# A change to a kernel

A Trainium2 kernel in Tile. Each change is traced through the code before it is run; then its result is given, and at the end why.

## The inputs

From the reference program:

~~~python
D_MODEL = 1024
BATCH = 1
SEQ = 512
DEPTH = 2
DEC_BATCH = 1
DEC_SEQ = 256
PAST_LEN = 128
HEAD_DIM = 64
A_WIDTH = D_MODEL // 2
A_HEADS = A_WIDTH // HEAD_DIM
B_WIDTH = D_MODEL - A_WIDTH
IN_AB = 3 * A_WIDTH + 3 * B_WIDTH
DILATED_BRANCHES = ((128, 1), (512, 4), (2048, 16))
CONV_WIDTH = 3
ROPE_THETA = 500000.0
ROPE_DIM = HEAD_DIM // 4
RWKV_HEAD = 64
RWKV_HEADS = D_MODEL // RWKV_HEAD
DECAY_LORA = 64
AAA_LORA = 64
GATE_LORA = 128
GN_EPS = 64e-5
N_MEM = 256
CA_HEADS = 4
CA_HEAD_DIM = D_MODEL // CA_HEADS
FF_RAW = -(-8 * D_MODEL // 3)
D_FF = -(-FF_RAW // 256) * 256
N_EVEN = (DEPTH + 1) // 2
N_ODD = DEPTH // 2
RMS_EPS = 1e-6
NEG_INF = -1e30
kernel_name = 'hybrid_dilated_conv_rwkv7_encoder'
~~~

The reference program's inputs, by name, type and shape:

~~~text
x_prompt: float32 [1, 512, 1024]
x_sample: float32 [1, 256, 1024]
mem_prompt: float32 [1, 256, 1024]
mem_sample: float32 [1, 256, 1024]
norm_mix: float32 [2, 1024]
norm_cross: float32 [2, 1024]
norm_mem: float32 [2, 1024]
norm_ffn: float32 [2, 1024]
norm_final: float32 [1024]
ab_w_in: float32 [1, 1024, 3072]
ab_w_out: float32 [1, 1024, 1024]
ab_conv: float32 [1, 3, 512]
rw_mu: float32 [1, 6, 1024]
rw_wr: float32 [1, 1024, 1024]
rw_wk: float32 [1, 1024, 1024]
rw_wv: float32 [1, 1024, 1024]
rw_wo: float32 [1, 1024, 1024]
rw_w0: float32 [1, 2, 1024]
rw_w1: float32 [1, 2, 1024, 64]
rw_w2: float32 [1, 2, 64, 1024]
rw_a0: float32 [1, 2, 1024]
rw_a1: float32 [1, 2, 1024, 64]
rw_a2: float32 [1, 2, 64, 1024]
rw_g1: float32 [1, 1024, 128]
rw_g2: float32 [1, 128, 1024]
rw_kk: float32 [1, 1024]
rw_ka: float32 [1, 1024]
rw_rk: float32 [1, 16, 64]
rw_lnx_w: float32 [1, 1024]
rw_lnx_b: float32 [1, 1024]
ca_wq: float32 [2, 1024, 1024]
ca_wkv: float32 [2, 1024, 2048]
ca_wo: float32 [2, 1024, 1024]
ffn_wgu: float32 [2, 1024, 5632]
ffn_wdown: float32 [2, 2816, 1024]
~~~

## The kernel

This version passes the check below. Parts that the changes do not touch are left out, as marked.

~~~python
import copy
import itertools
from contextlib import ExitStack, contextmanager
import concourse.bass as bass
import concourse.tile as tile
from concourse import mybir
from concourse.masks import make_identity
F32 = mybir.dt.float32
F32R = mybir.dt.float32r
I32 = mybir.dt.int32
AF = mybir.ActivationFunctionType
OP = mybir.AluOpType
AX = mybir.AxisListType
PSUM = bass.MemoryType.PSUM
D = 1024
KT = 8
SP, SS = 512, 256
T = SP + SS
SEQS = ((0, SP), (SP, T))
# ... lines 20 to 28 left out
class Net:
# ... lines 30 to 35 left out
        self.W, self.seqs = T, SEQS
        self.slots, self.wide = None, False
# ... lines 38 to 40 left out
    def big(self, name):
        pool, n = self.bigs
        tag, n = ("t", n) if self.slots else ("i", self.small) if name in ("xi", "kvr", "e", "tab") else ("t", n)
        return pool.tile([128, self.W], F32, name=name, tag=tag, bufs=n)
    def at(self, n):
        f = copy.copy(self)
        f.W, f.seqs = n, ((0, n),)
        return f
# ... lines 49 to 54 left out
    def open_x(self, side="right"):
        self.res = self.tc.tile_pool(name="res", bufs=1, side=side, reuse_waits="tile")
# ... lines 57 to 59 left out
    def save_x(self, to, q):
        s0, s1 = SEQS[q]
        for m in range(KT):
            self.nc.sync.dma_start(to[q][m], self.x[m][:, s0:s1])
    def of(self, q):
        s0, s1 = SEQS[q]
# ... lines 66 to 68 left out
    def normed_of(self, q):
        s0, s1 = SEQS[q]
# ... lines 71 to 75 left out
    def open_dense(self, small=3):
        self.dn = ExitStack()
        pool = lambda name, bufs=1, **kw: self.dn.enter_context(self.tc.tile_pool(name=name, bufs=bufs, reuse_waits="tile", **kw))
        self.wp = pool("wp", 2)
        self.xsp = pool("xsp")
        self.nrm = pool("nrm")
        self.bigs, self.small = (pool("bigs"), NBIG), small
        self.open_psum()
    def open_psum(self):
        self.pd = ExitStack()
        pool = lambda name, bufs: self.pd.enter_context(self.tc.tile_pool(name=name, bufs=bufs, space=PSUM, reuse_waits="tile"))
# ... lines 87 to 92 left out
    def phase(self, name="ph"):
        with self.tc.tile_pool(name=name, bufs=1, reuse_waits="tile") as p:
# ... lines 95 to 97 left out
    def consts(self):
        nc, a = self.nc, self.a
        self.ident = self.cst.tile([128, 128], F32, name="ident")
# ... lines 101 to 113 left out
    def p(self, name, i, m):
        c = self.col[name] + i * 8 + m
        return self.par[:, c:c + 1]
# ... lines 117 to 144 left out
    def square(self, m, x, acc=None, quick=False):
        nc = self.nc
        if m == 0:
            acc = self.nrm.tile([128, self.W], F32, name="acc", bufs=1)
            nc.scalar.activation(acc, x, AF.Square)
        else:
            sq = self.big("sq")
# ... lines 152 to 156 left out
    def rstd(self, acc, spread=True):
        nc, n = self.nc, self.W // 128
        ps = self.sm(8)
        acc = acc if type(acc) is tuple else (acc,)
# ... lines 161 to 175 left out
        return self.slots.tile([128, 514], F32, name="f" + n, bufs=8)
    def split(self, src, g=None, tag="xs", bufs=16):
        nc = self.nc
        hi, lo = self.pair(tag, bufs)
        if g is None:
            nc.scalar.copy(hi, src)
            nc.vector.tensor_sub(lo, src, hi.bitcast(F32))
        else:
            nc.scalar.activation(hi, src, AF.Copy, scale=g)
            nc.vector.scalar_tensor_tensor(lo, src, g, hi.bitcast(F32), op0=OP.mult, op1=OP.subtract)
        return hi, lo
    def norm_in(self, name, l):
        out, ps = [], None
# ... lines 189 to 196 left out
    def wcols(self, w, r0, nk, c0, n, keep=None):
# ... lines 198 to 203 left out
        W = min(n, 2048 // nk // 128 * 128 if nk > 1 else 512)
        cw = min(W, 1024 // max(2, nk) // 128 * 128)
        for g0 in range(c0, c0 + n, W):
            g = min(W, c0 + n - g0)
            raw = self.wp.tile([128, nk, W], F32, name="wraw", bufs=2)
            nc.sync.dma_start(raw[:, :, :g], w[r0:r0 + nk * 128, g0:g0 + g].rearrange("(k p) c -> p k c", p=128))
            for j in range(0, g, cw):
                m = min(cw, g - j)
                parts = []
                for k0 in range(0, nk, -(-nk // 2)):
                    k1 = min(nk, k0 - (-nk // 2))
                    hi = self.wp.tile([128, k1 - k0, cw], F32R, name="whi", bufs=4)
                    lo = self.wp.tile([128, k1 - k0, cw], F32R, name="wlo", bufs=4)
# ... lines 217 to 219 left out
                for i in range(0, m, 128):
                    if keep:
                        low = self.kept((*keep, (g0 + j + i) // 128), nk)
# ... lines 223 to 225 left out
    def wtiles(self, seq):
        nc = self.nc
        pool = self.slots or self.ph
        def load():
            for parts, nk, *scale in seq:
                for k0 in range(0, nk, 4):
                    n = min(4, nk - k0)
                    raw = (self.slot("a")[:, :512].rearrange("p (k c) -> p k c", c=128) if self.wide else
                           pool.tile([128, 4, 128], F32, name="traw", bufs=2))
# ... lines 235 to 242 left out
                    hi = pool.tile([128, 4, 128], F32R, name="thi", bufs=3)
                    lo = pool.tile([128, 4, 128], F32R, name="tlo", bufs=3)
# ... lines 245 to 257 left out
        ps = [self.pmm.tile([128, self.W], F32, name="mm") for _ in ws]
# ... lines 259 to 262 left out
    def mm(self, ps, w, xs, start=True, stop=True):
        for _ in self.mms(ps, w, xs, start, stop):
# ... lines 265 to 269 left out
    def mms(self, ps, w, xs, start=True, stop=True):
        nc = self.nc
        n = len(xs) if type(xs) is list else KT
        for k in range(n):
            xh, xl = xs[k] if type(xs) is list else next(xs)
# ... lines 275 to 281 left out
    def ffn(self, l, given=None, groups=((0, 8), (8, 16), (16, 22)), keep=None, outs=None):
# ... lines 283 to 285 left out
        low = ("gu",) if given else None
# ... lines 287 to 290 left out
        else:
            xs, acc = self.norm_in("norm_ffn", l)
# ... lines 293 to 329 left out
    def ffn_down(self, l, h0, hid, low=None):
# ... lines 331 to 335 left out
    def ffn_small(self, l, x, hid, part, h):
# ... lines 337 to 339 left out
        xs, acc = self.norm_in("norm_ffn", l)
# ... lines 341 to 353 left out
        for h0 in range(h, NH, 4):
            h1 = min(h0 + 4, NH)
            for j in range(h0, h1):
# ... lines 357 to 369 left out
                hi, lo = hid[j - h0]
# ... lines 371 to 378 left out
    def mem_norm(self):
        nc, acc = self.nc, None
        src = [self.a["mem"][128 * m:128 * m + 128] for m in range(KT)]
        for m in range(KT):
            t = self.big("mst")
            nc.sync.dma_start(t, src[m])
            acc = self.square(m, t, acc)
# ... lines 386 to 395 left out
    def mem_kv(self, l):
        nc, a = self.nc, self.a
        kvd = self.kvd[l]
        hl = []
        for m in range(KT):
            t = self.slots.tile([128, 512], F32, name="traw", bufs=2) if self.slots else self.big("mst")
# ... lines 402 to 418 left out
    def ca(self, l, kv):
        nc, a = self.nc, self.a
        KV = {}
        def load(h):
            for m in (2 * h, 2 * h + 1):
                for i, n in ((m, "K"), (KT + m, "V")):
                    t = self.at(512).big("kvr")
                    nc.sync.dma_start(t, self.kvd[l][i])
                    hl = [kv.tile([128, 512], F32R, name=n + s, bufs=2 if n == "K" else 3) for s in "hl"]
# ... lines 428 to 431 left out
        xs, acc = self.norm_in("norm_cross", l)
# ... lines 433 to 444 left out
        def attend(h, st):
            q = st["q"]
            pT = [self.ph.tile([128, 2, T], F32R, name="pT" + s, bufs=1) for s in "hl"]
            def turn(p, t2):
# ... lines 449 to 452 left out
                hi, lo = cut(pT, slice(None), slice(t2 * 256, t2 * 256 + 256))
# ... lines 454 to 507 left out
    def mixer0_tables(self, pool):
# ... lines 509 to 513 left out
        ts = [self.at(512).big("tab") for _ in range(3)]
# ... lines 515 to 532 left out
    def mixer0(self):
# ... lines 534 to 537 left out
        ps = None
# ... lines 539 to 560 left out
        def proj(col, scale=1.0):
# ... lines 562 to 583 left out
        def keys(p, o):
            z = rotary(proj(512 + p * 128))
            hi = [self.ph.tile([128, T], F32R, name="qk", bufs=12) for _ in heads]
            lo = [self.ph.tile([128, T], F32R, name="qk", bufs=12) for _ in heads]
# ... lines 588 to 602 left out
        def turned(o):
            v = o["v"]
            V = o["V"] = [self.ph.tile([128, 6, 128], F32R, name="V" + s, bufs=1) for s in "hl"]
            for h in range(2):
# ... lines 607 to 609 left out
                hi, lo = cut(V, slice(3 * h, 3 * h + 3))
                nc.scalar.copy(hi, ps)
                nc.vector.tensor_sub(lo, ps, hi.bitcast(F32))
        def attend(p, o):
            q, k = o["q"], o["k"]
            py = self.pmm.tile([128, T], F32, name="py", bufs=1)
            def turn(e, pT, hs, s0, t, n):
# ... lines 617 to 619 left out
                hi, lo = cut(pT, slice(0, n // 128), slice(t % 2 * 128, t % 2 * 128 + 128))
# ... lines 621 to 656 left out
        def conv(p, o):
# ... lines 658 to 664 left out
            for s0, s1 in SEQS:
                for j, x, y in ((0, 0, 1), (2, 1, 0)):
                    to = h[:, s0 + y:s1 - x]
# ... lines 668 to 671 left out
        def out(p, o):
            wa = self.wcols(w_out, p * 128, 1, 0, D)
# ... lines 674 to 682 left out
        part = lambda f, p: f(p, st[p])
# ... lines 684 to 689 left out
        weave((part(keys, 0), 2))
        weave((part(values, 0), 1))
# ... lines 692 to 695 left out
        weave((attends(), 52), (itertools.chain(*dense), 70), (mem_norm, 32, 12))
        weave((part(out, 3), 4))
# ... lines 698 to 700 left out
    def mixer1_tables(self, c):
        nc = self.nc
        self.tri = c.tile([128, 2, 128], F32, name="tri2")
        with self.tc.tile_pool(name="tri", bufs=1) as t:
# ... lines 705 to 707 left out
            for d in range(2):
                for r in range(2):
                    for q in range(2):
                        strict = q == d
                        nc.vector.tensor_scalar(tri[64 * r:64 * r + 64, d, 64 * q:64 * q + 64],
                                                v[64 * r:64 * r + 64, 64 * q:64 * q + 64],
                                                float(64 * (q - r) + strict), None, op0=OP.is_ge)
            nc.vector.tensor_copy(self.tri[:, 0, :], tri[:, 0, :])
            nc.vector.tensor_copy(self.tri[:, 1, 64:128], tri[:, 1, 64:128])
            nc.vector.tensor_copy(self.tri[:, 1, 0:64][:, ::-1], tri[:, 1, 0:64])
        self.gmu = c.tile([128, 2, 48], F32, name="gmu")
# ... lines 719 to 728 stand in the diff
        self.lane = c.tile([128, 2], F32, name="lanes")
        nc.vector.tensor_reduce(self.lane[:, 0:1], self.id32[:, 0:16], axis=AX.X, op=OP.add)
        nc.vector.tensor_reduce(self.lane[:, 1:2], self.id32[:, 16:32], axis=AX.X, op=OP.add)
        self.head0 = c.tile([128, 8, 64], mybir.dt.bfloat16, name="head0")
        nc.vector.memset(self.head0, 1.0)
# ... lines 734 to 736 left out
        nc.vector.tensor_scalar(self.ka[:, 0, :], self.par[:, k0:k0 + 8], 0.5, None, op0=OP.mult)
        nc.vector.tensor_scalar(self.ka[:, 1, :], self.par[:, k0:k0 + 8], -0.5, 1.0, op0=OP.mult, op1=OP.add)
        self.half = c.tile([128, 4, 8], F32, name="half")
        for i, nm in enumerate(("rw_w0", "rw_a0")):
            k0 = self.col[nm]
            nc.vector.tensor_scalar(self.half[:, 2 * i:2 * i + 2, :].rearrange("p a b -> p (a b)"),
                                    self.par[:, k0:k0 + 16], 0.5, None, op0=OP.mult)
    def rwkv_in(self, x, save, L):
# ... lines 745 to 753 left out
        def shift(m):
# ... lines 755 to 758 left out
            else:
                z = self.ph.tile([128, n + 2], F32, name=f"xn{m}")
# ... lines 761 to 763 left out
            nc.vector.scalar_tensor_tensor(z[:, 1:n + 1], s, self.p("norm_mix", 1, m), rstd, op0=OP.mult, op1=OP.mult)
            nc.gpsimd.tensor_add(x[m], z[:, 0:n], z[:, 2:n + 2])
        def mixed(i, tag="xs", bufs=16):
            for m in range(KT):
                if not xn[m]:
                    shift(m)
                t = self.big("xi")
                nc.scalar.activation(t, xn[m][:, 1:n + 1], AF.Copy, scale=self.mu[:, 0, 8 * i + m:8 * i + m + 1])
                nc.vector.scalar_tensor_tensor(t, x[m], self.mu[:, 1, 8 * i + m:8 * i + m + 1], t, op0=OP.mult, op1=OP.add)
                yield self.split(t, tag=tag, bufs=bufs)
        if self.slots:
            nxt, r = [], []
            for _ in self.small_low(x, L, mixed(FULL[0][1]), r, nxt):
# ... lines 777 to 779 left out
            return
        lora = self.wtiles([([w[0], w[1]] if len(w.shape) == 3 else [w], KT)
                            for w in (a[w][0] for w in ("rw_g1", "rw_w1", "rw_a1"))])
        def low(i):
            ps = self.pmm.tile([128, n], F32, name="mm")
# ... lines 785 to 791 stand in the diff
            ps = [(self.pmm.tile([128, n], F32, name="mm"), wc) for wc in itertools.islice(wcs, 3)]
            xs = []
            for m, xm in enumerate(mixed(i)):
                xs.append(xm)
                for t, wc in ps:
                    for _ in self.mms(t, wc[m:m + 1], [xm], m == 0, m == KT - 1):
                        pass
                yield
            for m in range(KT):
# ... lines 801 to 805 left out
                z = self.big("pt")
                nc.scalar.copy(z, t)
                nc.sync.dma_start(save[c, m], z)
                yield
        lows = itertools.chain(*[low(i) for i in LOW])
        fulls = [full(c, i) for c, i in FULL]
        p = -(-8 // PIECE[n])
        for _ in take(fulls[0], KT + 3):
            pass
        for _ in take(lows, p):
            pass
        weave((fulls[0], 3 + 5 * p), (lows, 2 * p))
        for g in fulls[1:]:
            yield from g
    def low_end(self, i, to, ps):
        nc = self.nc
        if LOW[i] == "a":
            nc.scalar.copy(to, ps)
        else:
            nc.scalar.activation(to, ps, AF.Tanh, scale=0.5 if LOW[i] == "g" else 1.0)
        if LOW[i] == "g":
            nc.vector.tensor_scalar(to, to, 0.5, 0.5, op0=OP.mult, op1=OP.add)
    def small_low(self, x, L, mix, rstd, nxt):
        nc, n = self.nc, PIECE[self.W]
        xs, sq = [], None
        for m in range(KT):
            xs.append(self.split(x[m]))
            sq = self.square(m, x[m], sq, True)
        yield
        w1 = [self.a[f"rw_{LOW[i]}1"][0] for i in LOW]
        w1 = [[w[0], w[1]] if len(w.shape) == 3 else [w] for w in w1]
        ws = self.wtiles([([p[512 * r:512 * r + 512] for p in w], 4, self.gmu[:, h, KT * i + 4 * r:KT * i + 4 * r + 4])
                          for i, w in zip(LOW, w1) for r in range(2) for h in range(2)])
        for j, i in enumerate(LOW):
            if j == len(LOW) - 1:
                t = self.big("x")
                nc.gpsimd.tensor_copy(t, x[KT - 1])
                x[KT - 1] = t
            ps = [self.pmm.tile([128, self.W], F32, name="mm") for _ in range(2)]
            for r in range(0, KT, 4):
                wr = [[next(ws) for _ in range(4)] for _ in ps]
                for k in range(0, 4, n):
                    for t, w4 in zip(ps, wr):
                        for q in range(k, k + n):
                            self.mm(t, w4[q:q + 1], xs[r + q:r + q + 1], r + q == 0, r + q == KT - 1)
# ... lines 851 to 857 stand in the diff
                rstd.append(self.rstd(sq))
                yield
            nc.gpsimd.tensor_mul(b, b, rstd[0])
            nc.gpsimd.tensor_mul(t, t, rstd[0])
# ... lines 862 to 867 stand in the diff
        for j, (c, i) in enumerate(FULL):
            xs, nxt = nxt, []
            it = mixed(FULL[j + 1][1]) if j + 1 < len(FULL) else iter(())
            w = a["rw_w" + c][0]
# ... lines 872 to 874 left out
            def out(m, ps):
                z = self.big("pt")
                nc.scalar.copy(z, ps)
# ... lines 878 to 883 left out
            pss = [self.pmm.tile([128, self.W], F32, name="mm") for _ in last]
            for r in range(0, KT, 4):
                wr = [[next(ws) for _ in range(4)] for _ in last]
                for k in range(0, 4, n):
                    for m, ps, w4 in zip(last, pss, wr):
                        for q in range(k, k + n):
                            for _ in self.mms(ps, w4[q:q + 1], xs[r + q:r + q + 1], r + q == 0, r + q == KT - 1):
# ... lines 891 to 896 left out
    def rwkv_out(self, z, x):
        nc = self.nc
        zs = []
        for s in z:
            t = self.big("zt")
            nc.sync.dma_start(t, s)
            zs.append(self.split(t))
        yield
        for m, w in enumerate(self.wcols(self.a["rw_wo"][0], 0, 8, 0, D)):
            ps = self.pmm.tile([128, self.W], F32, name="mm")
            yield from self.mms(ps, w, zs)
            t = self.big("xt")
# ... lines 909 to 912 left out
    def rwkv_out_part(self, k0, zs, x):
        for m, w in enumerate(self.wcols(self.a["rw_wo"][0], 128 * k0, len(zs), 0, D)):
            ps = self.pmm.tile([128, self.W], F32, name="mm")
            for _ in self.mms(ps, w, zs):
                pass
            self.nc.vector.tensor_add(x[m], x[m], ps)
    def head_rsqrt(self, sq, eps, scale, clamp, big, pool):
# ... lines 920 to 926 stand in the diff
        if clamp is None:
            nc.vector.tensor_scalar(w[:, :8], f, scale, eps, op0=OP.mult, op1=OP.add)
        else:
            nc.vector.tensor_scalar(w[:, :8], f, clamp, None, op0=OP.max)
        y = self.rsqrt_of(w, 8)
        bc = big("bc2").rearrange("p (t h c) -> p t h c", t=4, h=2)
        nc.scalar.copy(bc, y[:, :8].rearrange("p (t h) -> p t h", h=2).unsqueeze(3).to_broadcast([128, 4, 2, 64]))
        out = pool.tile([128, 512], F32, name="e")
# ... lines 935 to 941 stand in the diff
        units = [(0, [(p, slice(0, 512))]) for p in range(8)]
        units += [(1, [(p, slice(0, 256)), (p + 1, slice(256, 512))]) for p in range(0, 8, 2)]
        last, tc = [None], self.tc
        steps = ([(s, s, 0, s, 7 - s) for s in range(8)],
                 [(4 * c + s, 4 - 4 * c + s, c, s, 3 - s) for s in range(4) for c in range(2)])
        NG = 4
        t6 = lambda name: ph.tile([128, 8 * 65], F32, name=name, tag="t", bufs=6)[:, :W]
        tt = lambda name: self.tl.tile([128, W], F32, name=name, tag="tt", bufs=3)
        c8 = lambda t: t.rearrange("p (c t) -> p c t", c=NC_)
        flat = lambda t: t.rearrange("p a t -> p (a t)")
        lohi = [slice(0, 64), slice(64, 128)]
        quart = lambda d, i: slice(64 * d + 32 * i, 64 * d + 32 * i + 32)
        rc = lambda c: slice(W - c.stop, W - c.start)
        X_ = [ph.tile([128, 16, 128], F32, name=f"Xinv{i}") for i in range(2)]
        XL = ph.tile([128, 16, 32], F32, name="XL0")
        for X in X_:
            nc.vector.memset(X, 0.0)
        S_ = [ph.tile([128, 2, 128], F32, name=f"S{i}") for i in range(4)]
        for S in S_:
            nc.vector.memset(S, 0.0)
# ... lines 962 to 983 stand in the diff
            sq = t6("kksq")
            nc.scalar.activation(sq, kk, AF.Square)
            yield
            AR = []
            BK = []
# ... lines 989 to 999 stand in the diff
                return th
            for d in range(2):
                rv = (lambda t: t[:, ::-1]) if d else (lambda t: t)
                sg = second(0, d)
                nc.scalar.activation(sg, sg, AF.Copy, scale=0.5, bias=0.5)
                cu = t6("cu")
                nc.vector.tensor_tensor_scan(cu, self.head0.rearrange("p c t -> p (c t)"), sg, 0.0, OP.mult, OP.add)
                yield
                E = ph.tile([128, NC_ * 65], F32, name="E", tag="t", bufs=6).rearrange("p (c t) -> p c t", c=NC_)
                nc.gpsimd.memset(E[:, :, 0:1], 1.0)
                nc.scalar.activation(E[:, :, 1:65], c8(cu), AF.Exp, scale=-KAPPA)
                Ei = cu
                nc.scalar.activation(Ei, cu, AF.Exp, scale=KAPPA)
                nc.gpsimd.tensor_copy(dec[:, 8 * d:8 * d + 8], E[:, :, 64])
                if d == 0:
                    nkk = kk
                    rn = self.head_rsqrt(sq, 0.0, 1.0, 1e-24, t6, self.pp)
                    nc.vector.scalar_tensor_tensor(nkk, kk, -1.0, rn, op0=OP.mult, op1=OP.mult)
                yield
                bk = ph.tile([128, NC_, 2, 64], F32, name=f"bk{d}", bufs=3 - d)
                ar = ph.tile([128, NC_, 2, 64], F32, name=f"ar{d}", bufs=3 - d)
                AR.append(ar)
                nc.gpsimd.tensor_mul(ar[:, :, d, :], c8(rv(nkk)), E[:, :, 0:64])
                to = ar[:, :, 1 - d, :]
                nc.gpsimd.tensor_mul(to[:, :, ::-1] if d else to, c8(rv(r)), E[:, :, 1:65])
                th = second(1, d)
                yield
                ka = t6("kka")
                nc.vector.scalar_tensor_tensor(ka, th, 1.0, rv(nkk), op0=OP.add, op1=OP.mult)
                nc.vector.scalar_tensor_tensor(bk[:, :, d, :], c8(ka), -0.5, c8(Ei), op0=OP.mult, op1=OP.mult)
                for p, c in parts:
                    to = th[:, rc(c) if d else c]
                    nc.scalar.activation(to, to, AF.Identity, scale=self.ka[:, 0, p:p + 1], bias=self.ka[:, 1, p:p + 1])
                yield
                nc.gpsimd.tensor_mul(th, th, rv(k))
                nc.vector.tensor_mul(bk[:, :, 1 - d, :], c8(th), c8(Ei))
                if d == 0:
                    ks = th
                else:
                    nc.gpsimd.tensor_add(ks, ks, th[:, ::-1])
# ... lines 1040 to 1052 stand in the diff
            o["G"] = []
            AR, BK = o["AR"], o["BK"]
            o["X"] = X_[u % 2]
            st = steps[units[u][0]]
            for i in range(NG):
                gt = ph.tile([128, 2, 2, 2, 128], F32, name="G", bufs=7)
                ps = [self.pg.tile([128, 2, 2, 128], F32, name=f"g{h}") for h in range(2)]
                for j in range(2):
                    for d in range(2):
                        c = st[2 * i + j][d]
                        for h in range(2):
                            nc.tensor.matmul(ps[h][:, j, d, :], lhsT=flat(BK[d][lohi[h], c]), rhs=flat(AR[d][lohi[h], c]),
# ... lines 1065 to 1067 left out
                o["G"].append(gt)
                for q in range(4):
                    d, f = q // 2, (q % 2) * 32
                    qs = slice(32 * q, 32 * q + 32)
                    nc.scalar.copy(XL[qs, 4 * i:4 * i + 4, :].rearrange("p (s h) i -> p s h i", h=2),
# ... lines 1073 to 1077 left out
            xt = ph.tile([128, 16, 32], F32, name="lane", tag="Y", bufs=1)
            nc.vector.transpose(xt.rearrange("p m (a s) -> p m a s", a=2), XL.rearrange("p u (a m) -> p m a u", a=2))
            xr = ph.tile([128, 32, 16], F32, name="xr", tag="xr", bufs=1)[:, :16]
            nc.vector.scalar_tensor_tensor(xr, xt[:, :, 0:16], self.lane[:, 0:1], xt[:, :, 16:32], op0=OP.mult, op1=OP.add)
# ... lines 1082 to 1115 left out
        def merge(u, o):
# ... lines 1117 to 1139 left out
            for d in range(2):
                nc.scalar.copy(X[quart(d, 0), :, quart(d, 1)], ps[quart(d, 0)])
            yield
        def scan(u, o):
            q, parts = units[u]
            st = steps[q]
            AR, BK, dec, G, X = o["AR"], o["BK"], o["dec"], o["G"], o["X"]
            v2 = ph.tile([128, NC_, 2, 64], F32, name="v2", bufs=1)
            for p, c in parts:
                b = slice(c.start // 64, c.stop // 64)
                v = v2[:, b, 1, :]
                nc.sync.dma_start(v, rkv[q]["v", p].rearrange("p (c t) -> p c t", t=64))
                nc.scalar.copy(v2[:, b, 0, :], v[:, ::-1, ::-1])
            y = o["y"] = tt("y")
            todo = [0]
            def pour():
                todo[0] += rate[2 + u] / 24
                while todo[0] >= 1:
                    todo[0] -= 1
                    with tc.issue_after(last[0].ins):
                        next(fill, None)
            def mm(o, lhsT, rhs, start=False):
                last[0] = nc.tensor.matmul(o, lhsT=lhsT, rhs=rhs, start=start, stop=False, skip_group_check=True)
            def ahead(i):
                g = st[2 * i:2 * i + 2]
                uv = ph.tile([128, 2, 2, 128], F32, name="uv", bufs=2)
                ps = self.pe.tile([128, 2, 128], F32, name="e")
# ... lines 1167 to 1173 stand in the diff
                    for d in range(2):
                        nc.tensor.transpose(ps[:, j, d, :], flat(BK[d][:, s[d]]), self.ident)
                nc.scalar.copy(bt, ps)
                return uv, bt
            state, left = {}, {}
# ... lines 1179 to 1182 left out
            for i in range(NG):
                uv, bt = nxt
                for j in range(2):
                    s0, s1, ch, before, after = st[2 * i + j]
                    cd = (s0, s1)
# ... lines 1188 to 1190 left out
                    for h in range(2):
                        for d in range(2):
                            mm(P[lohi[d], lohi[h]], G[i][:, j, h, d, lohi[d]], uv[:, j, d, lohi[h]], h == 0)
                    if before:
                        for d in range(2):
                            mm(P[lohi[d]], AR[d][:, cd[d], d, :], S0[:, d, :])
                    pour()
                    R = ph.tile([128, 128], F32, name="R", bufs=1)
                    nc.scalar.copy(R, P)
                    for h in range(2):
                        mm(U[:, lohi[h]], X[:, 4 * i + 2 * j + h, :], R[:, lohi[h]])
                    nc.scalar.copy(uv[lohi[0], j, 0, :], U[lohi[0]])
# ... lines 1203 to 1205 left out
                    if after:
                        for d in range(2):
                            for h in range(2):
                                mm(Z[lohi[h], d, :], bt[:, j, d, lohi[h]], uv[:, j, d, lohi[h]])
                        S1 = S_[2 * ch + before % 2]
                        for h in range(2):
                            to = S1[lohi[h], :, lohi[h]]
                            if before:
                                nc.vector.tensor_add(to, Z[lohi[h]], left[ch][lohi[h]])
                            else:
                                nc.vector.tensor_copy(to, Z[lohi[h]])
                    ycols = [slice(64 * n, 64 * n + 64) for n in (s0, 7 - s1)]
                    for d in range(2):
                        for h in range(2):
                            mm(ybank[lohi[h], ycols[d]], uv[:, j, d, lohi[h]], G[i][:, j, h, d, lohi[1 - d]], fresh[h])
# ... lines 1221 to 1224 left out
                    if after:
                        state[ch] = S1
                        if after > 1:
                            left[ch] = ph.tile([128, 2, 64], F32, name="Sd", bufs=2)
                            c, w = s0 + 1, 8 + s1 - s0
                            for h in range(2):
                                nc.gpsimd.tensor_mul(left[ch][lohi[h]], S1[lohi[h], :, lohi[h]],
                                                     dec[lohi[h], c:c + w + 1:w].unsqueeze(2).to_broadcast([64, 2, 64]))
                    if j == 0 and i + 1 < NG:
                        nxt = ahead(i + 1)
                    pour()
                    yield
            nc.scalar.copy(y, ybank)
# ... lines 1238 to 1249 stand in the diff
            nc.vector.tensor_mul(y, y, self.head_rsqrt(sq, 64e-5, 1.0 / 64, None, tt, self.pp))
            for p, c in parts:
# ... lines 1252 to 1259 stand in the diff
                if u < NU - 1:
                    nc.sync.dma_start(zs[q][p], z)
            yield
        NU = len(units)
        st = [{} for _ in range(NU)]
        part = lambda f, u: f(u, st[u]) if 0 <= u < NU else iter(())
        more = lambda n: (take(fill, int(n + .5)), n + 1)
        rate = [n * r / sum(f) for n, f in zip(self.fill_len(), FILL) for r in f]
# ... lines 1268 to 1274 stand in the diff
        for n in "krv":
            t = ph.tile([128, W], F32, name="io" + n, bufs=1)
            for c in (slice(0, SS), slice(SS, 2 * SS)):
                nc.sync.dma_start(t[:, c], zs[1][len(z)])
                z.append(t[:, c])
# ... lines 1280 to 1285 left out
    def fill(self, l, f, xsave, rkv, L, zs):
        nc = self.nc
        hid = [f.slot("a").bitcast(F32R) for j in range(4)]
        hid = [(t[:, 0:256], t[:, 256:512]) for t in hid]
        x = [t[:, 256 * j:256 * j + 256] for t in [f.slot("a") for m in range(KT // 2)] for j in range(2)]
        for m in range(KT):
            nc.sync.dma_start(x[m], xsave[1][m])
        yield from f.ffn_small(0, x, hid, self.xpart, EARLY)
        for m in range(KT):
            nc.sync.dma_start(xsave[1][m], x[m])
        yield
        yield from f.rwkv_in(x, rkv[1], L[1])
        f = f.at(512)
        yield from f.mem_kv(l)
        yield from f.rwkv_out([zs[0][m] for m in range(KT)], xsave[0])
    def mixer1(self, l=1):
        tc, nc = self.tc, self.nc
        with tc.tile_pool(name="spill", bufs=1, space=bass.MemoryType.DRAM) as dram:
            dt = lambda n, w: dram.tile([128, w], F32, name=n)
            xsave = self.xsave
# ... lines 1306 to 1315 stand in the diff
                self.of(1).ffn_down(0, 0, self.hid)
                tc.cur_priority += 100
                self.save_x([None, self.xpart], 1)
                for _ in g:
                    pass
# ... lines 1321 to 1323 left out
            f = self.at(SS)
            with tc.tile_pool(name="lora", bufs=1, side="right") as lora, \
                    tc.tile_pool(name="fill", bufs=1, side="right", reuse_waits="tile") as f.slots:
                f.nrm, f.bigs = f.slots, (f.slots, 2)
# ... lines 1328 to 1341 stand in the diff
                for (s0, s1), src in zip(SEQS[::-1], xsave[::-1]):
                    for m in range(KT):
                        nc.sync.dma_start(self.x[m][:, s0:s1], src[m])
                f.wide, f.pmm, x = True, self.pmm, [x[:, SP:] for x in self.x]
                f.rwkv_out_part(0, z[:6], x)
                f.rwkv_out_part(6, z[6:], x)
    def ffn_end(self, l, hid, outs):
        nc = self.nc
        ws = list(self.wcols(self.a["ffn_wdown"][l], DFF - 128 * len(hid), len(hid), 0, D))
        for q, (s0, s1) in enumerate(SEQS):
            f = self.of(q)
            hl = [(h[:, s0:s1], l[:, s0:s1]) for h, l in hid]
            acc = None
            for m in range(KT):
                ps = f.pmm.tile([128, f.W], F32, name="mm")
                f.mm(ps, ws[m], hl)
                nc.vector.tensor_add(f.x[m], f.x[m], ps)
                acc = f.square(m, f.x[m], acc, True)
            rstd = f.rstd(acc)
            for m in range(KT):
                g = self.p("norm_final", 0, m)
                nc.vector.scalar_tensor_tensor(f.x[m], f.x[m], g, rstd, op0=OP.mult, op1=OP.mult)
                nc.sync.dma_start(outs[q][m * 128:m * 128 + 128, :], f.x[m])
def cut(p, *i):
    return [t[(slice(None), *i)] for t in p]
# ... lines 1367 to 1370 left out
        for _ in range(max(1, int(n))):
            if next(g, True) is not None:
                return
        for _ in range(max(1, int(1 / n))):
            yield
def take(g, n):
    for _ in range(n):
# ... lines 1378 to 1380 left out
def weave(*parts):
    parts = [[s[0] if s else 0, n, g] for g, n, *s in parts]
    while parts:
        q = min(parts, key=lambda q: q[0] / q[1])
        q[0] += 1
        if next(q[2], True) is not None:
            parts.remove(q)
def go(n, xs, ys):
    dram = n.ctx.enter_context(n.tc.tile_pool(name="kvd", bufs=1, space=bass.MemoryType.DRAM))
# ... lines 1390 to 1392 left out
    n.xsave = [[dram.tile([128, s1 - s0], F32, name=f"xsave{q}{m}") for m in range(KT)] for q, (s0, s1) in enumerate(SEQS)]
# ... lines 1394 to 1396 left out
    def cross(l):
        with n.tc.tile_pool(name="kv", bufs=1) as kvp:
            with n.phase():
                n.ca(l, kvp)
    with n.tc.tile_pool(name="m0c", bufs=1) as n.m0c, n.phase():
# ... lines 1402 to 1406 left out
    n.hsp = n.tc.tile_pool(name="hs", bufs=1, reuse_waits="tile")
# ... lines 1408 to 1429 left out
LOW = {5: "g", 1: "w", 4: "a"}
# ... lines 1431 to 1462 left out
~~~

## The check

Each version is built for the chip and then run in the instruction-level simulator with its race detector on. The run must end, and the outputs must be finite and agree with the reference within bounds. A version can fail by a data race, a semaphore race, a deadlock, NaN or inf, wrong values, a read of memory that it has not written, or a refusal by the build. The simulator fills memory that was never written with NaN and refuses most reads of bytes that still belong to an earlier tile. Tile gives a tile its slot at its first write; tiles of one tag take their slots in the order in which the code first writes them, while other ready work may be reordered; a deadlock over slots is found when the kernel is built.

## Change 1, to the kernel above

~~~diff
--- before.py
+++ after.py
@@ -719,10 +719,16 @@
         n = self.col["norm_mix"] + KT
         self.nc.gpsimd.tensor_mul(self.gmu.rearrange("p a (i m) -> p (a i) m", m=KT), self.mu.rearrange("p a (i m) -> p (a i) m", m=KT),
                              self.par[:, n:n + KT].unsqueeze(1).to_broadcast([128, 12, KT]))
-        self.blk = c.tile([128, 128], F32, name="blk")
-        nc.vector.memset(self.blk, 0.0)
-        for h in range(2):
-            nc.vector.memset(self.blk[64 * h:64 * h + 64, 64 * h:64 * h + 64], 1.0)
+        self.blk = c.tile([128, 2], F32, name="blk")
+        self.blkr, self.cen = [c.tile([128, 128], F32R, name=n) for n in ("blkr", "cen")]
+        with self.tc.tile_pool(name="blks", bufs=1) as t:
+            blk = t.tile([128, 128], F32, name="blkt")
+            nc.vector.memset(blk, 0.0)
+            for h in range(2):
+                nc.vector.memset(blk[64 * h:64 * h + 64, 64 * h:64 * h + 64], 1.0)
+            nc.vector.tensor_copy(self.blk, blk[:, 0:128:64])
+            nc.scalar.copy(self.blkr, blk)
+            nc.vector.scalar_tensor_tensor(self.cen, blk, -1.0 / 64, self.ident, op0=OP.mult, op1=OP.add)
         self.id32 = c.tile([128, 32], F32, name="id32")
         for q in range(4):
             nc.vector.tensor_copy(self.id32[32 * q:32 * q + 32, :], self.ident[32 * q:32 * q + 32, 32 * q:32 * q + 32])
@@ -785,7 +791,11 @@
             yield from self.mms(ps, lora, mixed(i, "xl", 8))
             t = self.big("pt")
             self.low_end(i, t, ps)
-            nc.sync.dma_start(L["wag".index(LOW[i])], t)
+            if LOW[i] == "g":
+                nc.sync.dma_start(L["g"], t)
+            else:
+                for to, part in zip(L[LOW[i]], self.split(t, tag="xl", bufs=8)):
+                    nc.sync.dma_start(to, part.bitcast(F32))
             yield
         def full(c, i):
             wcs = self.wcols(a["rw_w" + c][0], 0, 8, 0, D, (c,))
@@ -851,7 +861,7 @@
                     if j == len(LOW) - 1:
                         nxt += itertools.islice(mix, n)
                     yield
-            t, b = L["wag".index(LOW[i])], self.big("pt")
+            t, b = L["g"] if LOW[i] == "g" else self.big("pt"), self.big("pt")
             nc.scalar.copy(t, ps[0])
             nc.scalar.copy(b, ps[1])
             if j == 0:
@@ -862,6 +872,12 @@
             nc.gpsimd.tensor_add(t[:, 1:], t[:, 1:], b[:, :-1])
             nc.gpsimd.tensor_add(t[:, :-1], t[:, :-1], b[:, 1:])
             self.low_end(i, t, t)
+            if LOW[i] != "g":
+                hi, lo = self.big("pt").bitcast(F32R), self.big("pt").bitcast(F32R)
+                nc.scalar.copy(hi, t)
+                nc.vector.tensor_sub(lo, t, hi.bitcast(F32))
+                for to, part in zip(L[LOW[i]], (hi, lo)):
+                    nc.sync.dma_start(to, part.bitcast(F32))
         yield
     def small_in(self, mixed, nxt, save):
         nc, a, n = self.nc, self.a, PIECE[self.W]
@@ -920,7 +936,7 @@
         nc = self.nc
         ps = pool.tile([128, 4, 2], F32, name="e")
         for t in range(4):
-            nc.tensor.matmul(ps[:, t, :], lhsT=sq[:, t * 128:(t + 1) * 128], rhs=self.blk[:, 0:128:64],
+            nc.tensor.matmul(ps[:, t, :], lhsT=sq[:, t * 128:(t + 1) * 128], rhs=self.blk,
                              start=True, stop=True)
         w = self.tp.tile([128, 16], F32, name="rs_w")
         f = ps.rearrange("p t h -> p (t h)")
@@ -935,7 +951,7 @@
         for t in range(4):
             nc.tensor.transpose(out[:, t * 128:(t + 1) * 128], bc[:, t].rearrange("p h c -> p (h c)"), self.ident)
         return out
-    def mixer1_scan(self, L, rkv, zs, bvs, fill):
+    def mixer1_scan(self, L, Ld, rkv, zs, bvs, fill):
         nc, a, ph = self.nc, self.a, self.ph
         KAPPA = 0.6065306597126334
         W, NC_ = 512, 8
@@ -962,22 +978,30 @@
         def wide(lhsT, rhs, pool):
             ps = pool.tile([128, W], F32, name="e")
             for (c, l), r in zip(lhsT, rhs):
-                nc.tensor.matmul(ps[:, c], lhsT=l, rhs=r, start=True, stop=True)
+                n = len(l)
+                for i in range(n):
+                    nc.tensor.matmul(ps[:, c], lhsT=l[i], rhs=r[i], start=i == 0, stop=i == n - 1)
             return ps
+        ranks = {}
+        def low(q):
+            if q not in ranks:
+                s0, s1 = SEQS[q]
+                ranks[q] = {n: [ph.tile([128, SP], F32R, name=f"l{n}{d}", bufs=1)[:, :s1 - s0] for d in range(2)] for n in "wa"}
+                for n, ts in ranks[q].items():
+                    for d, t in enumerate(ts):
+                        for i, p in enumerate(Ld[q][n]):
+                            nc.sync.dma_start(t[64 * i:64 * i + 64].bitcast(F32), p[64 * d:64 * d + 64])
+            return ranks[q]
         def prep(u, o):
             q, parts = units[u]
             np_, p0 = len(parts), parts[0][0]
-            Lq = L[q]
+            Lq = low(q)
             io = {}
             for n in ("k", "r", "v"):
                 io[n] = ph.tile([128, W], F32, name="io" + n, bufs=1)
                 for p, c in parts:
                     nc.sync.dma_start(io[n][:, c], rkv[q][n, p])
             k, r, v = io["k"], io["r"], io["v"]
-            w2 = ph.tile([128, 2, 256], F32, name="w2r", bufs=1)
-            for i, n in enumerate(("rw_w2", "rw_a2")):
-                for d in range(2):
-                    nc.sync.dma_start(w2[64 * d:64 * d + 64, i, :128 * np_], a[n][0, d][:, 128 * p0:128 * (p0 + np_)])
             kk = t6("kk")
             for p, c in parts:
                 nc.scalar.activation(kk[:, c], k[:, c], AF.Copy, scale=self.p("rw_kk", 0, p))
@@ -989,11 +1013,24 @@
             dec = ph.tile([128, 2 * NC_], F32, name="dec", bufs=3)
             o.update(AR=AR, BK=BK, dec=dec)
             ks = None
+            w2s, order = [], [(i, d) for d in range(2) for i in range(2)]
+            def fetch():
+                if order:
+                    i, d = order.pop(0)
+                    w2 = [ph.tile([128, 256], F32R, name="w2" + s, bufs=1)[:, :128 * np_] for s in "hl"]
+                    raw = ph.tile([128, 256], F32, name="w2r", bufs=1)[:, :128 * np_]
+                    for rows in lohi:
+                        nc.sync.dma_start(raw[rows], a[("rw_w2", "rw_a2")[i]][0, d][:, 128 * p0:128 * (p0 + np_)])
+                    nc.scalar.copy(w2[0], raw)
+                    nc.vector.tensor_sub(w2[1], raw, w2[0].bitcast(F32))
+                    w2s.append(w2)
+            fetch()
             def second(i, d):
-                rows = lohi[d]
                 th = t6("th")
-                ps = wide([(c, w2[rows, i, 128 * j:128 * j + 128]) for j, (p, c) in enumerate(parts)],
-                          [Lq[i][rows]] * np_, self.pp)
+                l, w2 = Lq["wa"[i]][d], w2s.pop(0)
+                ps = wide([(c, [t[:, 128 * j:128 * j + 128] for t in w2]) for j, (p, c) in enumerate(parts)],
+                          [(l, l)] * np_, self.pp)
+                fetch()
                 for p, c in parts:
                     to = th[:, rc(c)][:, ::-1] if d else th[:, c]
                     nc.scalar.activation(to, ps[:, c], AF.Tanh, scale=0.5, bias=self.half[:, 2 * i + d, p:p + 1])
@@ -1040,13 +1077,13 @@
                 BK.append(bk)
                 yield
             nc.gpsimd.tensor_mul(ks, ks, r)
-            rks = []
+            hi, lo = t6("kh").bitcast(F32R), t6("kl").bitcast(F32R)
             for p, c in parts:
-                rk = ph.tile([128, 128], F32, name="rk", bufs=2)
-                nc.vector.tensor_scalar_mul(rk, self.blk, self.p("rw_rk", 0, p))
-                rks.append((c, rk))
+                nc.scalar.activation(hi[:, c], ks[:, c], AF.Copy, scale=self.p("rw_rk", 0, p))
+                nc.vector.scalar_tensor_tensor(lo[:, c], ks[:, c], self.p("rw_rk", 0, p), hi[:, c].bitcast(F32),
+                                               op0=OP.mult, op1=OP.subtract)
             bv = t6("bv")
-            nc.vector.tensor_mul(bv, wide(rks, [ks[:, c] for _, c in parts], self.pp), v)
+            nc.vector.tensor_mul(bv, wide([(slice(0, W), [self.blkr] * 2)], [(hi, lo)], self.pp), v)
             nc.sync.dma_start(bvs[u], bv)
             yield
         def inverse(u, o):
@@ -1167,7 +1204,7 @@
                 for j, s in enumerate(g):
                     nc.tensor.transpose(ps[:, j, :], flat(v2[:, s[0]]), self.ident)
                 for d in range(2):
-                    nc.scalar.activation(uv[:, :, d, :], ps, AF.Copy, scale=self.blk[:, 64 - 64 * d:65 - 64 * d])
+                    nc.scalar.activation(uv[:, :, d, :], ps, AF.Copy, scale=self.blk[:, 1 - d:2 - d])
                 bt = ph.tile([128, 2, 2, 128], F32, name="BT", bufs=2)
                 ps = self.pe.tile([128, 2, 2, 128], F32, name="e")
                 for j, s in enumerate(g):
@@ -1238,12 +1275,16 @@
         def tail(u, o):
             q, parts = units[u]
             y = o["y"]
+            g2 = self.tl.tile([128, 256], F32, name="g2", bufs=1)[:, :128 * len(parts)]
+            nc.sync.dma_start(g2, a["rw_g2"][0][:, 128 * parts[0][0]:128 * (parts[-1][0] + 1)])
+            hi, lo = tt("yh").bitcast(F32R), tt("yl").bitcast(F32R)
+            nc.scalar.copy(hi, y)
+            nc.vector.tensor_sub(lo, y, hi.bitcast(F32))
+            yield
+            ps = wide([(slice(0, W), [self.cen] * 2)], [(hi, lo)], self.pp)
+            nc.vector.tensor_copy(y, ps)
             bv = tt("bv2")
             nc.sync.dma_start(bv, bvs[u])
-            g2 = self.tl.tile([128, 256], F32, name="g2", bufs=1)[:, :128 * len(parts)]
-            nc.sync.dma_start(g2, a["rw_g2"][0][:, 128 * parts[0][0]:128 * (parts[-1][0] + 1)])
-            ps = wide([(slice(0, W), self.blk)], [y], self.pp)
-            nc.vector.scalar_tensor_tensor(y, ps, -1.0 / 64, y, op0=OP.mult, op1=OP.add)
             sq = tt("ysq")
             nc.scalar.activation(sq, y, AF.Square)
             yield
@@ -1252,8 +1293,8 @@
                 nc.scalar.activation(y[:, c], y[:, c], AF.Identity, scale=self.p("rw_lnx_w", 0, p), bias=self.p("rw_lnx_b", 0, p))
             nc.gpsimd.tensor_add(y, y, bv)
             yield
-            ps = wide([(c, g2[:, 128 * j:128 * j + 128]) for j, (p, c) in enumerate(parts)],
-                      [L[q][2]] * len(parts), self.pp)
+            ps = wide([(c, [g2[:, 128 * j:128 * j + 128]]) for j, (p, c) in enumerate(parts)],
+                      [[L[q]["g"]]] * len(parts), self.pp)
             nc.vector.tensor_mul(y, y, ps)
             o["z"] = [y[:, c] for _, c in parts]
             for (p, c), z in zip(parts, o["z"]):
@@ -1268,7 +1309,7 @@
         weave((part(prep, 0), 12), more(rate[0]))
         weave((part(inverse, 0), 16), (part(prep, 1), 12), more(rate[1]))
         for u in range(NU + 1):
-            weave((part(scan, u), 17), (part(inverse, u + 1), 16), (part(tail, u - 1), 4), (part(prep, u + 2), 12))
+            weave((part(scan, u), 17), (part(inverse, u + 1), 16), (part(tail, u - 1), 5), (part(prep, u + 2), 12))
         for _ in fill:
             pass
         z = []
@@ -1306,10 +1347,11 @@
             zs = [[dt(f"zs{q}{m}", s1 - s0) for m in range(KT)] for q, (s0, s1) in enumerate(SEQS)]
             rkv = [{(n, m): dt(f"{n}{q}{m}", s1 - s0) for n in "rkv" for m in range(KT)} for q, (s0, s1) in enumerate(SEQS)]
             bvs = [dt(f"bvs{u}", 512) for u in range(12)]
-            Ld = [dt(f"l0{n}", SP) for n in "wag"]
+            Ld = [{n: [dt(f"l{q}{n}{s}", s1 - s0) for s in "hl"] for n in "wa"} for q, (s0, s1) in enumerate(SEQS)]
+            Ld[0]["g"] = dt("l0g", SP)
             with self.phase():
                 self.save_x(xsave, 0)
-                g = self.at(SP).rwkv_in([x[:, :SP] for x in self.x], rkv[0], Ld)
+                g = self.at(SP).rwkv_in([x[:, :SP] for x in self.x], rkv[0], Ld[0])
                 for _ in range(2):
                     next(g)
                 tc.cur_priority -= 100
@@ -1328,14 +1370,14 @@
                 self.mixer1_tables(lora)
                 f.gmu = self.gmu
                 with tc.tile_pool(name="tail", bufs=1, side="right", reuse_waits="tile") as self.tl, self.phase(), ExitStack() as c:
-                    L = [[lora.tile([128, s1 - s0], F32, name=f"l{q}{n}") for n in "wag"] for q, (s0, s1) in enumerate(SEQS)]
-                    for d, t in zip(Ld, L[0]):
-                        nc.sync.dma_start(t, d)
+                    L = [dict(g=lora.tile([128, s1 - s0], F32, name=f"l{q}g")) for q, (s0, s1) in enumerate(SEQS)]
+                    nc.sync.dma_start(L[0]["g"], Ld[0]["g"])
+                    L[1].update(Ld[1])
                     pool = lambda name, bufs: c.enter_context(tc.tile_pool(name=name, bufs=bufs, space=PSUM, reuse_waits="tile"))
                     f.pmm = f.psm = pool("fmm", 2)
                     for n in ("pg", "pc", "pe", "py", "pp"):
                         setattr(self, n, pool(n, 1))
-                    y = self.mixer1_scan(L, rkv, zs, bvs, self.fill(l, f, xsave, rkv, L, zs))
+                    y = self.mixer1_scan(L, Ld, rkv, zs, bvs, self.fill(l, f, xsave, rkv, L, zs))
                     z = [f.split(t) for t in y]
                 self.open_x("left")
                 self.open_dense(2)
~~~

### Trace

1. The diff, hunk by hunk.
 - `mixer1_tables`: `blk` becomes [128,2]. New F32R `blkr` and `cen` are built from a scratch `blkt`.
 - `rwkv_in.low`: "w" and "a" results are split (tag "xl", bufs 8) and sent to DRAM as hi/lo; "g" is sent whole.
 - `small_low`: `t` is `L["g"]` or `self.big("pt")`. After `low_end`, two more `self.big("pt")` tiles hold hi and lo.
 - `head_rsqrt`: rhs is `self.blk`, [128,2].
 - `wide` takes lists. `low(q)` loads four F32R tiles (bufs=1) from `Ld`. `fetch` loads and splits w2.
 - End of `prep`: `kh`/`kl` from `t6`, one product against `blkr`.
 - `ahead`: the scale column is `blk[:, 1 - d:2 - d]`.
 - `tail`: `yh`/`yl` from `tt`, the `cen` product, one more yield, weave weight 5.
 - `mixer1`: `Ld` is a list of dicts of DRAM tiles, and `L` holds only "g" plus `Ld[1]`.

2. Tables. Old `blk[:, 0:128:64]` took columns 0 and 64; the new `blk` holds exactly those, so old column 64-64d is new column 1-d: d=0 gives 64 and 1, d=1 gives 0 and 0. The indices agree. `cen` = blk·(-1/64) + ident, so cen applied to y gives y minus the head mean. It is symmetric, so its use as lhsT is correct. `blkt` is fully written by the first memset, before all three readers.

3. Dense `low`, q=0. `L` is `Ld[0]`, with keys "w", "a" and "g", the last set by `Ld[0]["g"] = dt("l0g", SP)`. `split` writes hi on ScalarE and lo on VectorE from `t`, and both are DMA'd to [128,512] DRAM tiles. Tag "xl" has 8 buffers for hi and lo together, and this adds one pair after the products that read the earlier pairs. Nothing pins a slot here.

4. `small_low`, slot capacity. Which pool serves `self.big("pt")`? `fill` calls `f.rwkv_in(x, rkv[1], L[1])`. `f.slots` is set by `as f.slots`, so the branch `if self.slots:` runs `small_low`. In `big`, `tag, n = ("t", n) if self.slots`, with `pool, n = self.bigs` and `f.bigs = f.slots, (f.slots, 2)` giving the pair `(f.slots, 2)`. Every `big` tile of `f`, whatever its name, therefore shares tag "t" with 2 slots.

5. First trip, j=0, LOW[5]="g". `t` is `L["g"]`, a tile of the lora pool. `b` takes one "t" slot. The final block is skipped because `LOW[i] != "g"` is false. The last `sq` holds the other slot only until `self.rstd(sq)` has read it, so the trip goes through.

6. Middle trip, j=1, LOW[1]="w". `nc.scalar.copy(t, ps[0])` gives `t` slot 0. `nc.scalar.copy(b, ps[1])` gives `b` slot 1. The multiplications by `rstd[0]` and the adds into `t` follow; the last add, `t[:, :-1] + b[:, 1:]`, is the last reader of `b`. `low_end(i, t, t)` rewrites `t` in place. Then `nc.scalar.copy(hi, t)` first-writes `hi`. Slot 0 holds `t`, which this instruction reads, and `b` is finished, so `hi` takes slot 1.

7. Next comes `nc.vector.tensor_sub(lo, t, hi.bitcast(F32))`. This is the first write of `lo` and needs a slot of tag "t". Slot 0 belongs to `t` and slot 1 to `hi`, and this instruction reads both. `t` cannot be released before its last accessor, which is this subtraction; `hi` has this subtraction and its DMA still to come. Could reordering help? No: `t` is read by the very instruction that waits for a slot. Could `lo` alias `t`? It is a separate `self.big("pt")` call, hence a separate tile. The instruction waits on itself, on every schedule.

8. Last trip, j=2, LOW[4]="a". Here `t = self.big("x")` receives x[7] and `x[KT - 1] = t`. `mixed` keeps reading `x[m]`, also for the later FULL passes, so this tile holds one "t" slot for a long time. The new `t` takes the second, and `b` has none before `t` can be finished, since the adds into `t` read `b`. The old text took `t` from lora, so only x and `b` held slots. This is a second cycle, met after step 7.

9. `low(q)` and `Ld`. Each tile is [128,512] F32R; i=0 fills rows 0-63 with hi and i=1 rows 64-127 with lo, from rows 64d of the DRAM pair. Contracting 128 rows against w2 duplicated in both halves gives (hi+lo)·w2, with w2 hi and w2 lo as two accumulating products. `start=i == 0` opens and `i == n - 1` closes one group over columns `c`. For two parts, the second part's start clears bits only after the first group is complete, so its data stands. The q=1 tiles share tags with q=0, but `prep(7)` is woven at u=5 and `prep(8)` at u=6, so the old readers are emitted first.

10. `fetch`. Order is (0,0),(1,0),(0,1),(1,1), and the calls are `second(0,d)`, `second(1,d)`, which match. `w2s.pop(0)` precedes the product, and `fetch` follows it, so one buffer suffices.

11. `tail` with tt bufs=3. `y`, `yh`, `yl` are three; after the product, `bv2` and `ysq` reuse the two freed slots. `bc2` comes after the `ysq` reads. The next `y` is first written at the end of `scan`. `kh`, `kl` and `bv` in tag "t" of 6 stand beside `ks` alone, four in all. GpSimd touches no PSUM in the new lines.

12. Space. Four 2 KiB rank tiles come in, while 6 KiB of lora tiles and the `rk` pair go out. The full total cannot be formed from the printed lines, and the growth is small.

13. Weighing. The first fault met is the 2-slot tag in `small_low` at the "w" trip: `lo` needs a slot while its own instruction reads both occupants. It is independent of timing, and the slot allocator should find it when the kernel is built. The "a" trip would repeat it in another form. The other new accesses close. The forecast is a deadlock over slots.

Verdict before the run: it deadlocks (chance of passing: 3 in 100).

### Result

The version deadlocked.

~~~text
DeadlockException: Deadlock detected!
Tile fa_16517 (needed by I-16518, InstMemset from kernel.py::768) is waiting for a slot of tag 'fa' (without tag= or offset=, a tile's tag is its name) of pool 'fill' (bufs=8); all of that tag's slots are held by fa_11444, fa_16316, fa_16327, fa_16367, fa_16378, fa_16466, fa_16477, fa_16506.
Tile pt_16279 (needed by I-16281, InstTensorTensor from kernel.py::878) is waiting for a slot of tag 't' of pool 'fill' (bufs=2); all of that tag's slots are held by pt_16269, pt_16278.
Tile tlo_16751 (needed by I-16753, InstDMACopy from kernel.py::247) is waiting for a slot of tag 'tlo' (without tag= or offset=, a tile's tag is its name) of pool 'fill' (bufs=3); all of that tag's slots are held by tlo_16613, tlo_16619, tlo_16689.
Tile traw_16864 (needed by I-16865, InstDMACopy from kernel.py::238) is waiting for a slot of tag 'traw' (without tag= or offset=, a tile's tag is its name) of pool 'fill' (bufs=2); all of that tag's slots are held by traw_16748, traw_16801.
Tile thi_16750 (needed by I-16752, InstTensorCopy from kernel.py::245) is waiting for a slot of tag 'thi' (without tag= or offset=, a tile's tag is its name) of pool 'fill' (bufs=3); all of that tag's slots are held by thi_16612, thi_16618, thi_16688.
Tile g2_20767 (needed by I-20768, InstDMACopy from kernel.py::1279) is waiting for a slot of tag 'g2' (without tag= or offset=, a tile's tag is its name) of pool 'tail' (bufs=1); all of that tag's slots are held by g2_19780.
Tile w2r_20090 (needed by I-20091, InstDMACopy from kernel.py::1023) is waiting for a slot of tag 'w2r' (without tag= or offset=, a tile's tag is its name) of pool 'ph' (bufs=1); all of that tag's slots are held by w2r_19871.
Tile w2h_19869 (needed by I-19874, InstTensorCopy from kernel.py::1024) is waiting for a slot of tag 'w2h' (without tag= or offset=, a tile's tag is its name) of pool 'ph' (bufs=1); all of that tag's slots are held by w2h_19856.
[cut]
~~~

## Trying a fix

Step 7 found it: `pt_16279`, needed by InstTensorTensor I-16281 at line 878, is `lo`; `pt_16269` and `pt_16278` are `t` and `hi` on both "t" slots. Step 8's `x` copy leaves the "a" trip one slot, so the repair must fit one. The message is cut.

~~~diff
--- before.py
+++ after.py
@@ -862,6 +862,7 @@
                         nxt += itertools.islice(mix, n)
                     yield
-            t, b = L["g"] if LOW[i] == "g" else self.big("pt"), self.big("pt")
-            nc.scalar.copy(t, ps[0])
+            t, b = L["g"] if LOW[i] == "g" else ps[0], self.big("pt")
+            if LOW[i] == "g":
+                nc.scalar.copy(t, ps[0])
             nc.scalar.copy(b, ps[1])
             if j == 0:
@@ -869,14 +870,16 @@
                 yield
             nc.gpsimd.tensor_mul(b, b, rstd[0])
-            nc.gpsimd.tensor_mul(t, t, rstd[0])
-            nc.gpsimd.tensor_add(t[:, 1:], t[:, 1:], b[:, :-1])
-            nc.gpsimd.tensor_add(t[:, :-1], t[:, :-1], b[:, 1:])
+            nc.vector.tensor_mul(t, t, rstd[0])
+            nc.vector.tensor_add(t[:, 1:], t[:, 1:], b[:, :-1])
+            nc.vector.tensor_add(t[:, :-1], t[:, :-1], b[:, 1:])
             self.low_end(i, t, t)
             if LOW[i] != "g":
-                hi, lo = self.big("pt").bitcast(F32R), self.big("pt").bitcast(F32R)
+                hi = self.big("pt").bitcast(F32R)
                 nc.scalar.copy(hi, t)
-                nc.vector.tensor_sub(lo, t, hi.bitcast(F32))
-                for to, part in zip(L[LOW[i]], (hi, lo)):
-                    nc.sync.dma_start(to, part.bitcast(F32))
+                nc.sync.dma_start(L[LOW[i]][0], hi.bitcast(F32))
+                nc.vector.tensor_sub(t, t, hi.bitcast(F32))
+                lo = self.big("pt").bitcast(F32R)
+                nc.scalar.copy(lo, t)
+                nc.sync.dma_start(L[LOW[i]][1], lo.bitcast(F32))
         yield
     def small_in(self, mixed, nxt, save):
~~~

For "w" and "a", `t` now stays in the matmul's PSUM tile, so `b`, `hi` and `lo` can follow one another through a single "t" slot, even beside `x`. VectorE replaces GpSimd where PSUM is touched, and SBUF does not grow. The PSUM tile is held longer, until `lo` is copied, but that waits only for the `hi` transfer. A later slot cycle in `tail` or a space refusal may still be hidden. Chance of passing: 72 in 100.

The patched version passed the check.

The pass confirms the cycle's cure, not step 8; the patch was not run on a chip. "leaves the "a" trip one slot" took step 8 on trust, and left-out lines of `shift` may rebind `x[m]`. "waits only for the `hi` transfer" is false: the copy into `lo` waits for the subtraction that reads `hi`, and where no `x` copy holds a "t" slot, `lo` can take the slot of `b` without waiting for that transfer. VectorE also replaces GpSimd in the "g" trip, in SBUF. Given up: the early release of `ps[0]` in the "w" and "a" trips.

## Why change 1 failed

The deciding rule, that a tile takes its slot at its first write, comes from the check's text: an instruction that first-writes a tile while reading the holders of every slot of its tag waits on itself. Before the change `t` was a tile of the `lora` pool and no `hi` or `lo` was made, so `b` was the trip's own output tile in the tag.

On a chip. The build stops while the instructions are being ordered, so no program exists and nothing reaches a chip.

The trace in hindsight. The forecast was right, and steps 4, 6 and 7 decided it with the real cause.

Step 8 is false: "this tile holds one "t" slot for a long time" and "`b` has none". It rested on the left-out start of `shift`, which likely rebinds `x[m]`: `nxt += itertools.islice(mix, n)` has drawn all eight `m` before `t` is written, so the copy can then be done with. The message bears this out: seven of the eight `fa` holders are numbered after `lo`, so of the four tiles that hold `x` in `fill` at most one was still held, and `x[m]` cannot still lie in them when `mixed` reads it later. The patched version, which fits one slot, would pass either way. Step 13 repeats the claim with "in another form": the "a" trip would repeat the same form, `t`, `hi` and `lo`.

The pass of the patched version also settles the doubt of step 12 over space for the check.

To carry over. When a change adds scratch tiles in a helper whose names all map to one tag, count the tiles that the instruction first-writing the new one also reads: two inputs in a tag of two slots leave none for the output. Before claiming that another tile holds a slot for long, check that its last reader is printed.
